# A change to a kernel

A Trainium2 kernel in raw Bass. Each change is traced through the code before it is run; then its result is given, and at the end why.

## The inputs

From the reference program:

~~~python
D_MODEL = 1024
BATCH = 1
SEQ = 256
DEPTH = 1
MLA_HEADS = 8
MLA_NOPE = 64
MLA_ROPE = 32
MLA_QK = MLA_NOPE + MLA_ROPE
MLA_V = 64
MLA_W = MLA_HEADS * MLA_V
MLA_Q_RANK = 256
MLA_KV_RANK = 128
ROPE_THETA = 10000.0
Q_BLOCK = 128
RWKV_HEADS = 8
RWKV_N = 64
RWKV_W = RWKV_HEADS * RWKV_N
DECAY_LORA = 64
AAA_LORA = 64
GATE_LORA = 128
MIX_W = MLA_W + RWKV_W
MLA_IN = MLA_Q_RANK + MLA_KV_RANK + MLA_ROPE
RWKV_IN = 3 * RWKV_W + DECAY_LORA + AAA_LORA + GATE_LORA
IN_W = MLA_IN + RWKV_IN
N_GROUPS = 4
EXPERTS_PER_GROUP = 8
N_EXPERTS = N_GROUPS * EXPERTS_PER_GROUP
TOP_K = 2
D_EXPERT = 256
NORM_EPS = 1e-6
LNX_EPS = 64e-5
DEPTH_2 = 2
A_HEADS = 8
A_NOPE = 64
A_ROPE = 32
A_KV_RANK = 128
A_V_DIM = 64
A_SCALE = (A_NOPE + A_ROPE) ** -0.5
IDX_HEADS = 8
IDX_DIM = 64
TOPK_MAX = 256
B_HEADS = 4
B_QK_DIM = 64
B_V_DIM = 2 * B_QK_DIM
C_HEADS = 16
C_GROUPS = 4
C_HPG = C_HEADS // C_GROUPS
C_DIM = 64
CMP_LEN = 32
CMP_STRIDE = 16
CMP_HIDDEN = 128
SEL_BLOCK = 64
SEL_TOPN = 16
def setup_inputs(seed=0):
    out = dict(first_inputs(seed))
    for name, value in second_inputs(seed + 1).items():
        if name != "x":
            out[name + "_2"] = value
    return out
def setup_inputs(seed=0):
    import zlib
    import numpy as np
    out = dict(_drawn_inputs(seed))
    spreads = {}
    factors = {'g_cq': 3.49,
     'rw_w2': 3.15,
     'rw_k_k': 4.184,
     'rw_k_a': 4.534,
     'rw_lnx_g': 2.893,
     'rw_lnx_b': 3.533,
     'b_group': 5.366,
     'b_expert': 4.38,
     'norm_mix_2': 5.955,
     'norm_ffn_2': 6.47,
     'norm_final_2': 8.102,
     'ev_kv_gain_2': 8.0,
     'ev_lambda_2': 7.837,
     'ev_subln_2': 8.0,
     'od_cmp_pe_2': 15.657}
    for name, (base, spread) in spreads.items():
        noise = np.random.default_rng([zlib.crc32(name.encode()), seed]).standard_normal(out[name].shape)
        drawn = base * np.exp(spread * noise) if base else spread * noise
        out[name] = __import__('jax').numpy.asarray(drawn.astype(out[name].dtype))
    for name, factor in factors.items():
        out[name] = (out[name] * factor).astype(out[name].dtype)
    return out
~~~

## The kernel

This version passes the check below. Parts that the changes do not touch are left out, as marked.

~~~python
import math
from collections import namedtuple
from contextlib import ExitStack
import numpy as np
import concourse.bass as bass
from concourse import mybir
ALU = mybir.AluOpType
ACT = mybir.ActivationFunctionType
AX_X = mybir.AxisListType.X
F32 = mybir.dt.float32
BF16 = mybir.dt.bfloat16
F16 = mybir.dt.float16
I32 = mybir.dt.int32
P = 128
SEQ = 256
TT = SEQ // P
D = 1024
# ... lines 18 to 34 left out
N_GROUPS, PER_GROUP = 4, 8
# ... lines 36 to 76 left out
    before = (i < j).astype(np.float32) - (i < half)
# ... lines 78 to 98 left out
class Link:
    def __init__(self, eng, sem, base=0):
        self.eng, self.sem, self.base, self.n = eng, sem, base, 0
    def __call__(self, ins):
# ... lines 103 to 108 stand in the diff
class Stage:
    def __init__(self, nc, name, names):
        self.nc, self.name, self.names = nc, name, names
    def __enter__(self):
# ... lines 113 to 137 left out
class Projection:
    NAMES = ["gain_in", "w0_in", "w1_in", "recips", "rstd", "normed", "turned", "high_T", "low_T", "hi_ready", "lo_ready", "product",
             "moved", "norm_link"]
    def __init__(self, nc, name, ctx, con, src, gain, w, tiles, y, first, late=None, rooms=None, ready=None):
# ... lines 142 to 151 left out
        self.sT_hi = big_sb("sT_hi", [P, KC, SEQ], F16)
# ... lines 153 to 156 left out
        self.pY = ctx.enter_context(nc.psum_tensor(f"{name}_pY", [P, 2, TT, 512], F32))
    def take(self, sems):
        (self.gain_in, w0_in, w1_in, self.recips, self.rstd, self.normed, self.turned, self.high_T, self.low_T, self.hi_ready,
         self.lo_ready, self.product, self.moved, self.norm_link) = sems
# ... lines 161 to 168 left out
    def high_part(self, act, k):
# ... lines 170 to 174 left out
        else:
            act.wait_ge(self.w_in[k % 2], 16 * (k // 2))
            act.wait_ge(self.product, k - 1)
# ... lines 178 to 184 left out
    def begin_act(self, act):
# ... lines 186 to 204 left out
        for c in range(KC):
            act.wait_ge(self.turned, c // 2 + 1)
            self.nc.scalar.activation(self.sT_hi[:, c, :], self.pT[:, c // 2, c % 2 * SEQ:(c % 2 + 1) * SEQ], ACT.Copy,
                                      scale=self.gcol[:, c:c + 1]).then_inc(self.high_T, 1)
        self.high_part(act, 1)
    def begin_dve(self, dve):
# ... lines 211 to 214 left out
        for c in range(KC):
            dve.wait_ge(self.high_T, c // 2 * 2 + 2)
            self.nc.vector.scalar_tensor_tensor(self.sT_lo[:, c, :], self.pT[:, c // 2, c % 2 * SEQ:(c % 2 + 1) * SEQ],
                                                self.gcol[:, c:c + 1], self.sT_hi[:, c, :], ALU.mult,
# ... lines 219 to 247 left out
    def multiply(self, pe, k):
        n, slot = self.tiles[k][1], k % 2
        pe.wait_ge(self.hi_ready, k + 1)
        if k >= 2:
            pe.wait_ge(self.moved, k - 1)
        for term, (x, w) in enumerate(((self.sT_hi, self.w_hi), (self.sT_lo, self.w_hi), (self.sT_hi, self.w_lo))):
            if term == 2:
                pe.wait_ge(self.lo_ready, k + 1)
            for t in range(TT):
                for c in range(KC):
                    if k == 0 and t == 0 and term < 2:
                        pe.wait_ge(self.low_T if term else self.high_T, c + 1)
                    ins = self.nc.tensor.matmul(self.pY[:, slot, t, 0:n], x[:, c, t * P:(t + 1) * P], w[:, slot, c, 0:n],
                                                start=(term == 0 and c == 0), stop=(term == 2 and c == KC - 1),
                                                skip_group_check=True)
        ins.then_inc(self.product, 1)
    def move(self, act, k):
        at, n = self.tiles[k]
        act.wait_ge(self.product, k + 1)
        self.nc.scalar.activation(self.y[:, :, at:at + n], self.pY[:, k % 2, :, 0:n], ACT.Copy,
                                  scale=1.0 / W_SCALE).then_inc(self.moved, 1)
LateInputs = namedtuple("LateInputs", "x_in identity_in tile_in early_set squared")
Kept = namedtuple("Kept", "gain pick crowded selects parts marks")
LateInputs = namedtuple("LateInputs", "x_in identity_in tile_in early_set squared")
Kept = namedtuple("Kept", "gain pick crowded selects parts marks")
def pair_of(wt, n):
    return wt[:, n].rearrange("p c n -> p (c n)")[:, 0:2 * D].rearrange("p (c n) -> p c n", c=2)
def out_swiglu(nc, name, con, oT, w_out, wt, pairs_in, gain, n_blocks, w_gate, w_up, w_down, x, xn, start=(), last=None):
# ... lines 276 to 278 left out
    with ExitStack() as ctx:
# ... lines 280 to 293 left out
        pY = ctx.enter_context(nc.psum_tensor(f"{name}_pY", [P, TT, D], F32))
# ... lines 295 to 298 left out
        with Stage(nc, name, ["pair2_in", "pair3_in", "gain_in", "wo_hi", "wo_lo", "out_done", "x_added", "x_squares", "x_recips", "x_roots",
# ... lines 300 to 318 left out
            with nc.Block(no_gpsimd_drain=True) as block:
# ... lines 320 to 412 left out
                def _(dve):
# ... lines 414 to 434 left out
                    def add_out(t, n, order):
                        own = x[:, t, n * 512:(n + 1) * 512]
                        dve.wait_ge(out_done, order)
                        nc.vector.scalar_tensor_tensor(own, pY[:, t, n * 512:(n + 1) * 512], 1.0 / W_SCALE, own, ALU.mult,
# ... lines 439 to 475 left out
                    def add_final(t):
                        for n in range(2):
                            own = x[:, t, n * 512:(n + 1) * 512]
                            dve.wait_ge(summed, 2 * t + n + 1)
                            nc.vector.scalar_tensor_tensor(own, pY[:, t, n * 512:(n + 1) * 512], 1.0 / W_SCALE, own, ALU.mult,
# ... lines 481 to 500 left out
                def _(pe):
                    T = nc.tensor
                    def project(t, c, n, term, first, last):
                        source, by = ((oT_hi, wo_hi), (oT_lo, wo_hi), (oT_hi, wo_lo))[term]
                        return T.matmul(pY[:, t, n * 512:(n + 1) * 512], source[:, c, t * P:(t + 1) * P], by[:, c, n * 512:(n + 1) * 512],
                                        start=first, stop=last, skip_group_check=True)
# ... lines 507 to 514 left out
                    def clear(t, n, order):
                        pe.wait_ge(x_added, order)
                        T.matmul(pY[:, t, n * 512:(n + 1) * 512], zeros[:, 0:P], zeros[:], start=True, stop=False, skip_group_check=True)
# ... lines 518 to 528 left out
                    def down_one(s, t, j, half, n, stop):
                        h, w = ((h_hi, wd_hi), (h_hi, wd_lo), (h_lo, wd_hi))[n]
                        at = j * SEQ + t * P
                        return T.matmul(pY[:, t, half * 512:(half + 1) * 512], h[:, s, at:at + P], w[:, s, j, half * 512:(half + 1) * 512],
                                        start=False, stop=stop, skip_group_check=True)
# ... lines 534 to 589 left out
def all_experts(nc, con, keep, w_gate, w_up, w_down, scratch, x, ring, slots, pB, sems, x_summed):
# ... lines 591 to 596 left out
    gain, ident16 = keep.gain, keep.marks[:, 0:P]
# ... lines 598 to 609 left out
    pY = pB[:, 4:8, :].rearrange("p (t h) n -> p t (h n)", t=TT)
# ... lines 611 to 667 left out
    def vector(dve):
# ... lines 669 to 698 left out
        nc.vector.tensor_scalar(wT[:], pY[0:N_EXPERTS, 0, 0:SEQ], 1.0 / W_SCALE, None, ALU.mult).then_inc(wT_out, 1)
# ... lines 700 to 705 left out
        for t, half in X_ORDER:
            own = slice(half * 512, (half + 1) * 512)
            nc.vector.scalar_tensor_tensor(x[:, t, own], pY[:, t, own], 1.0 / W_SCALE, x[:, t, own], ALU.mult, ALU.add)\
                .then_inc(x_summed, 1)
    def tensor(pe):
        def all_sums(start, stop):
            for t in range(TT):
                for h in range(2):
                    ins = nc.tensor.matmul(pY[:, t, h * 512:(h + 1) * 512], zeros[:, 0:P], zeros[:],
                                           start=start, stop=stop, skip_group_check=True)
# ... lines 716 to 727 left out
        def down(e, s, turn):
            pe.wait_ge(down_lo, e + 3)
            pe.wait_ge(hidden_lo, e + 1)
            for t in range(TT):
                for j in range(NJ):
                    at = j * SEQ + t * P
                    for h, w in ((h_hi, wd_hi), (h_hi, wd_lo), (h_lo, wd_hi)):
                        for half in range(2):
                            ins = nc.tensor.matmul(pY[:, t, half * 512:(half + 1) * 512],
                                                   h[:, s, at:at + P],
                                                   w[:, s, j, half * 512:(half + 1) * 512],
                                                   start=False, stop=False, skip_group_check=True)
# ... lines 740 to 742 left out
        for c in range(KC):
            for t in range(TT):
                for n, part in enumerate(keep.parts):
# ... lines 746 to 748 left out
        for t in range(TT):
            ins = nc.tensor.transpose(pY[0:N_EXPERTS, 0, t * P:(t + 1) * P], keep.pick[:, t].rearrange("p g e -> p (g e)"),
# ... lines 751 to 786 left out
def few_experts(nc, con, keep, views, slots, sources, x, h, y, room, small, pB, sems, x_summed, select):
# ... lines 788 to 791 left out
    gain, selects = keep.gain, keep.selects
    ident16 = keep.marks[:, 0:P]
# ... lines 794 to 799 left out
    pY = pB[:, 4:8, :].rearrange("p (t h) n -> p t h n", t=TT)
    GATED, UPPED, DOWNED = 1, 2, 3
    LAST = N_SETS - 1
    weight_sums = pY[:, 1, 1, 0:N_EXPERTS].rearrange("p (g e) -> p g e", e=GROUP)
# ... lines 804 to 815 left out
    def scalar(act):
        for g in range(N_SETS):
# ... lines 818 to 821 left out
            if g == 0:
                for b in range(4):
                    act.wait_ge(slots_turned, b + 1)
                    nc.scalar.activation(
                        into_tokens[:, 2 * b:2 * b + 2, :].rearrange("p g n -> p (g n)"),
                        pY[:, b // 2, b % 2, :], ACT.Copy).then_inc(slots_ready, 1)
# ... lines 828 to 838 left out
    def vector(dve):
# ... lines 840 to 847 left out
        def add_half(half):
            for t in range(TT):
                dve.wait_ge(summed, TT * half + t + 1)
                into = x[:, t, half * 512:(half + 1) * 512]
                nc.vector.tensor_tensor(into, into, pY[:, t, half, :], ALU.add).then_inc(x_summed, 1)
# ... lines 853 to 855 left out
        pick = keep.pick.rearrange("p t g e -> p t (g e)")
# ... lines 857 to 882 left out
    def tensor(pe):
        ident = con["identity"]
        def gather(g):
            for b in range(2):
                for c in range(4 * b, 4 * b + 4):
                    for t in range(TT):
                        for n, part in enumerate(keep.parts):
# ... lines 890 to 902 left out
        def turn_slots():
            for n in range(N_SETS):
                if n == N_SETS - 2:
                    pe.wait_ge(weighted, 1)
                for t in range(TT):
                    at = (n % 2) * SEQ + t * P
                    ins = nc.tensor.matmul(pY[:, n // 4, n // 2 % 2, at:at + P], selects[:, t, n * P:(n + 1) * P],
# ... lines 910 to 944 left out
        def scatter(g, half):
            pe.wait_ge((y_left, y_right)[half], g + 1)
            for t in range(TT):
                ins = nc.tensor.matmul(pY[:, t, half, :], into_tokens[:, g, t * P:(t + 1) * P], y[:, half * 512:(half + 1) * 512],
                                       start=(g == 0), stop=(g == LAST), skip_group_check=True)
# ... lines 950 to 1006 left out
FIRST_TILES = [(MLA_IN + 3 * RW_W, 256), (0, Q_RANK), (Q_RANK, KV_RANK + MLA_ROPE)] + \
# ... lines 1008 to 1010 left out
class FirstTiles:
    def __init__(self, stack, nc, ring, more, keep):
# ... lines 1013 to 1030 left out
        room = Room(keep)
# ... lines 1032 to 1034 left out
        self.rooms = {"xn": early, "w_hi": later, "w_lo": later, "sT_hi": later, "sT_lo": Room(keep[:, 2048:3072])}
        self.sT = tuple(Room(keep[:, n * 1024:(n + 1) * 1024]).take([P, KC, SEQ], F16) for n in range(2))
# ... lines 1037 to 1071 left out
def first_in(nc, con, x, w, m, wt, tokens, shift_in, low, marks, positions, identity, late):
    W0, A0, K_K = range(3)
    n_tiles = len(FIRST_TILES)
    shift_of = [0, 3, 4]
    scale = MLA_QK ** -0.5
    with ExitStack() as ctx:
        sb = lambda n, s, d=F32: ctx.enter_context(nc.sbuf_tensor("fi_" + n, s, d))
        pr = Projection(nc, "in1", ctx, con, x, w["g_mix"], w["w_in"], FIRST_TILES, m.feat, (wt, None), rooms=m.rooms)
# ... lines 1080 to 1099 left out
        with Stage(nc, "in1", Projection.NAMES + side) as sems:
# ... lines 1101 to 1122 left out
            with nc.Block(no_gpsimd_drain=True) as block:
                @block.sync
                def _(sp):
                    def shift(j):
                        sp.wait_ge(pr.moved, j + 1)
# ... lines 1128 to 1137 left out
                    for k in range(2, n_tiles):
# ... lines 1139 to 1143 left out
                    for j in range(n_tiles - 4, n_tiles):
                        shift(j)
                @block.gpsimd
                def _(pool):
# ... lines 1148 to 1150 left out
                    for n, (into, source) in enumerate(early):
                        nc.gpsimd.dma_start(into, source, allow_slow_non_contiguous=n == 0).then_inc(early_in, 16)
                    nc.gpsimd.dma_start(m.mu[:, lora_part:], mixing[:, lora_part:]).then_inc(mu_in, 16)
                    for into, source in rows:
                        nc.gpsimd.dma_start(into, source, allow_slow_non_contiguous=True).then_inc(rows_in, 16)
# ... lines 1156 to 1161 stand in the diff
                    pool.wait_ge(rest_in, 16 * len(rest))
                    link(nc.gpsimd.tensor_copy(low[:, 0, :], con["identity"]))
                    link(nc.gpsimd.tensor_copy(low[:, 1, :], con["diagonal"]))
                    link(nc.gpsimd.tensor_copy(marks[:, 0:P], con["identity"]))
                    link(nc.gpsimd.tensor_copy(marks[:, P:3 * P], con["counting"]))
                @block.scalar
                def _(act):
# ... lines 1169 to 1187 left out
                    for k in range(n_tiles):
                        if 1 <= k < n_tiles - 1:
# ... lines 1190 to 1241 left out
                def _(dve):
# ... lines 1243 to 1300 left out
                    for k in range(n_tiles):
                        if 1 <= k < n_tiles - 1:
# ... lines 1303 to 1310 left out
                        if k == 2:
                            dve.wait_ge(pr.moved, 2)
# ... lines 1313 to 1316 left out
                        if k == 3:
                            dve.wait_ge(pr.moved, 3)
# ... lines 1319 to 1366 left out
                def _(pe):
                    ident = con["identity"]
                    T = nc.tensor
                    def lora(t):
                        for which, bank in ((W0, (2, 1)[t]), (A0, (3, 2)[t])):
                            T.matmul(sc[:, bank, :], con["counting"][0:1, P:2 * P], m.row[0:1, which, :], start=True, stop=False,
                                     skip_group_check=True)
                        pe.wait_ge(lora_out, 1)
                        T.matmul(sc[:, (2, 1)[t], :], loraT[0:64, t, 0, :], m.lora[0:64, 0, :], start=False, stop=True,
                                 skip_group_check=True)
                        T.matmul(sc[:, (3, 2)[t], :], loraT[64:P, t, 0, :], m.lora[64:P, 0, :], start=False, stop=True,
                                 skip_group_check=True).then_inc(lora_done, 1)
# ... lines 1379 to 1385 left out
                    for k in range(n_tiles):
                        pr.multiply(pe, k)
                        if k == 2:
                            pe.wait_ge(pr.low_T, KC)
                            pe.wait_ge(pr.moved, 2)
# ... lines 1391 to 1394 left out
                        if k == 3:
# ... lines 1396 to 1404 left out
                            pe.wait_ge(pr.moved, 3)
# ... lines 1406 to 1431 left out
                            ins.then_inc(k_made, 1)
                        if k == 7:
                            pe.wait_ge(v_out, 1)
                            for u in range(PAIR_UNITS):
                                for t in range(TT):
# ... lines 1437 to 1442 stand in the diff
            "xt_half", "half_done", "half_out", "last_done", "final_x", "cleared", "r_done", "rhs_ready", "u_done", "u_ready",
            "z_done", "z_ready", "y_done", "recips", "y_roots", "vlink"]
TAIL_NAMES = ["router_in", "gains_made", "wo0_in", "wo1_in", "wo_hi", "wo_lo", "mla_scaled", "rw_done", "mix_turned", "sT_hi_out", "sT_lo_out",
              "out_done", "x_added", "x_squares", "x_recips", "x_roots", "normed", "xn_turned", "xT_left", "xT_right", "routed",
              "centred", "gap", "gate_exps", "experts_chosen", "counted", "xn_hi", "xn_lo", "flag_set", "x_summed", "end_squares", "end_recips",
              "end_roots"]
V_LEVELS = 2
def first_mix(nc, con, m, out, low, shifted, x, wt, w, ring, views, slots, expert, h, scratch, keep, start):
# ... lines 1451 to 1458 left out
    with ExitStack() as ctx:
# ... lines 1460 to 1471 left out
        pB = ctx.enter_context(nc.psum_tensor("rw_pB", [P, 8, 512], F32))
        wide = lambda n: work[:, n * TT * RW_W:(n + 1) * TT * RW_W].rearrange("p (t n) -> p t n", t=TT)
        decay, undo, before, tmp = (wide(n) for n in range(4))
# ... lines 1475 to 1491 left out
        P_BANK, O_BANK = (0, 1), (2, 3)
# ... lines 1493 to 1504 left out
        sT_hi, sT_lo = m.sT
# ... lines 1506 to 1514 left out
        xn_hi16, xn_lo16 = keep.parts
# ... lines 1516 to 1524 left out
        with Stage(nc, "rw", RW_NAMES + TAIL_NAMES + ["few_" + n for n in FEW_NAMES] + ["moe_" + n for n in MOE_NAMES]) as sems:
# ... lines 1526 to 1533 left out
            def select(t, lo, hi):
# ... lines 1535 to 1539 left out
                return nc.vector.tensor_tensor(keep.selects[:, tiles, lo * CAP:hi * CAP].rearrange(kinds[1], n=CAP),
                                               at_place[:, tiles, lo:hi].unsqueeze(len(shape) - 1).broadcast_to(shape),
                                               ids.broadcast_to(shape), ALU.is_equal)
            few = few_experts(nc, con, keep, views, slots, expert, x, h, few_y[:], Room(m.spare), small, pB, few_sems, x_summed, select)
            every_expert = all_experts(nc, con, keep, *expert, scratch, x, ring, slots, pB, moe_sems, x_summed)
            def if_few(eng):
                eng.wait_ge(flag_set, 1)
                return eng.value_load(keep.crowded[:], min_val=0, max_val=1)
            (heads_turned, k_out, qr_out, v_scaled, scored, least, exped, probs_turned, probs_left, probs_right, summed, placed,
             mla_squares, mla_recips, mla_roots, v_mixed, kk_recips, kk_roots,
             sums, ends, exps, carried, fed, turned, out_a, small_done, small_out, off_v, off_p, x_new, xt_new, w_done,
             w_out, x_done, pair_done, pair_out, masked, xt_half, half_done, half_out, last_done, final_x, cleared, r_done,
             rhs_ready, u_done, u_ready, z_done, z_ready, y_done, recips, y_roots, vlink) = sems
            with nc.Block(no_gpsimd_drain=True) as block:
                @block.sync
                def _(sp):
# ... lines 1556 to 1563 left out
                    sp.dma_start(keep.gain[:], cols(w["g_ffn"])).then_inc(router_in, 16)
# ... lines 1565 to 1608 left out
                def _(pe):
# ... lines 1610 to 1674 left out
                    def read_v(t, bank, which, stop):
                        for h in range(RW_H):
                            ins = T.matmul(pB[:, bank, hs(h)], AEBF[:, t * RW_H + h, which * P:(which + 1) * P], v[:, t, hs(h)],
                                           start=(h == 0), stop=stop, skip_group_check=True)
                        return ins
                    def from_state(bank, which):
                        for j in range(HP):
                            ins = T.matmul(pB[:, bank, j * P:(j + 1) * P], turned4[:, HP + j, which * P:(which + 1) * P], Z[:, j, :],
                                           start=False, stop=True, skip_group_check=True)
# ... lines 1684 to 1688 left out
                    def read_u(t):
                        for h in range(RW_H):
                            ins = T.matmul(pB[:, Y_BANK[t], hs(h)], AEBF[:, t * RW_H + h, P:2 * P], U[:, t, hs(h)],
                                           start=False, stop=True, skip_group_check=True)
                        ins.then_inc(y_done, 1)
                    def score(u):
# ... lines 1695 to 1697 left out
                        for i in range(2):
                            own = into[:, i, 0:NCOL].rearrange("p (a k) -> p a k", k=P)[:, 0:3:2, :]
                            T.matmul(own, low[:, 0, :], low[:, 1, :].unsqueeze(1).broadcast_to([P, 2, P]), start=True, stop=False,
                                     skip_group_check=True)
                        for t, c0, nk in SPAN:
                            for i in range(2):
                                T.matmul(into[:, i, c0:c0 + nk], m.qnT[half(i), u, t * P:(t + 1) * P], m.knT[half(i), u, 0:nk],
                                         start=False, stop=False, skip_group_check=True)
                        for t, c0, nk in SPAN:
                            for i in range(2):
                                group, h = divmod(2 * u + i, 4)
                                own = slice(32 * h, 32 * h + 32)
                                ins = T.matmul(into[:, i, c0:c0 + nk], m.qrT[own, group, t * P:(t + 1) * P], m.krT[own, group, 0:nk],
                                               start=False, stop=True, skip_group_check=True)
# ... lines 1712 to 1722 left out
                    def add_values(u):
# ... lines 1724 to 1729 left out
                        for n, (t, kb) in enumerate(((0, 0), (1, 0), (1, 1))):
                            for i in range(2):
                                at = t * P + i * MLA_V
                                ins = T.matmul(pB[:, O_BANK[u % 2], at:at + MLA_V], ET[:, u % 2, i, n * P:(n + 1) * P],
                                               m.v[:, kb, u * P + i * MLA_V:u * P + (i + 1) * MLA_V], start=(n == 0 and i == 0),
                                               stop=(n != 1), skip_group_check=True)
# ... lines 1736 to 1747 left out
                    for bank, at in ((Z_DECAY, 0), (Z_RATE, P)):
                        for t in range(TT):
# ... lines 1750 to 1754 left out
                            for h in range(t * HP // 2, (t + 1) * HP // 2):
                                for n in range(TT):
                                    ins = T.matmul(ends_at[:, h:h + 1], sig[:, n, h * P:(h + 1) * P], con["decay_ends"][:, n:n + 1],
                                                   start=(n == 0), stop=(n == TT - 1), skip_group_check=True)
                    ins.then_inc(ends, 1)
                    pe.wait_ge(k_out, 2)
                    pe.wait_ge(qr_out, 1)
# ... lines 1762 to 1767 stand in the diff
                        if u == 0:
                            pe.wait_ge(exps, 6)
                        turn_probs(u)
                        if u > 0:
                            add_values(u - 1)
                    add_values(PAIR_UNITS - 1)
                    pe.wait_ge(placed, PAIR_UNITS)
                    turn(0)
                    pe.wait_ge(out_a, HP)
# ... lines 1777 to 1799 left out
                    for j in range(HP):
                        ms = slice(j * P, (j + 1) * P)
                        T.matmul(pB[:, S_BANK, ms], kd[:, 0, ms], v[:, 0, ms], start=(j == 0), stop=False, skip_group_check=True)
# ... lines 1803 to 1806 left out
                    for j in range(HP):
                        ms = slice(j * P, (j + 1) * P)
                        ins = T.matmul(pB[:, S_BANK, ms], bd[:, 0, ms], U[:, 0, ms], start=False, stop=True, skip_group_check=True)
# ... lines 1810 to 1832 left out
                    def multiply(t, c, half_no, term, first, last):
                        source, by = ((sT_hi, m.wo_hi), (sT_lo, m.wo_hi), (sT_hi, m.wo_lo))[term]
                        return T.matmul(pB[:, O_HALVES[t][half_no], :], source[:, c, t * P:(t + 1) * P],
                                        by[c][:, half_no * 512:(half_no + 1) * 512], start=first, stop=last, skip_group_check=True)
# ... lines 1837 to 1879 left out
                    earlier, every = keep.marks[:, P:2 * P], keep.marks[:, 2 * P:3 * P]
# ... lines 1881 to 1885 left out
                                           stop=(i == len(terms) - 1))
                    ins.then_inc(counted, 1)
                    held = if_few(pe)
                    with pe.If(held < 1):
# ... lines 1890 to 1895 stand in the diff
                    def exps_of(u):
                        act.wait_ge(least, u + 1)
                        if u >= 2:
                            act.wait_ge(probs_turned, u - 1)
# ... lines 1900 to 1906 left out
                    def right(u):
                        act.wait_ge(probs_turned, u + 1)
                        if u >= 2:
                            act.wait_ge(summed, u - 1)
                        copy(ET[:, u % 2, 1, :], pB[:, P_BANK[1], 0:NCOL]).then_inc(probs_right, 1)
                    def decays(t):
                        act.wait_ge(sums, TT + t + 1)
                        nc.scalar.activation(decay[:, t, :], pB[:, Z_DECAY[t], :], ACT.Exp, scale=-DECAY).then_inc(exps, 1)
                        nc.scalar.activation(undo[:, t, :], pB[:, Z_DECAY[t], :], ACT.Exp, scale=DECAY).then_inc(exps, 1)
                        nc.scalar.activation(before[:, t, :], pB[:, Z_RATE[t], :], ACT.Exp, scale=-DECAY).then_inc(exps, 1)
# ... lines 1917 to 1927 left out
                    copy(m.qrT.rearrange("p u n -> p (u n)"), pB[:, QR_BANK, :], -scale).then_inc(qr_out, 1)
                    act.wait_ge(ends, 1)
                    nc.scalar.activation(carry[:], ends_at, ACT.Exp, scale=-DECAY).then_inc(carried, 1)
                    decays(0)
                    decays(1)
# ... lines 1933 to 1941 stand in the diff
                            copy(A64[:, t].rearrange("p (m e) c -> p m e c", e=2)[:, :, e, :], small_of(t, e)).then_inc(small_out, 1)
                    for u in range(HP):
                        act.wait_ge(turned, u + 1)
                        copy(turned4[:, u, :], pB[:, TURN_BANKS[u], :]).then_inc(out_a, 1)
                    small(0)
# ... lines 1947 to 1994 left out
                    def high_T(t, n, order):
                        act.wait_ge(mix_turned, order)
                        copy(quad(sT_hi, t, n), chunks(turned_bank[t, n])).then_inc(sT_hi_out, 1)
# ... lines 1998 to 2047 left out
                def _(dve):
# ... lines 2049 to 2119 left out
                    def place(u):
# ... lines 2121 to 2124 left out
                        vec.tensor_tensor(out[:, :, u * P:(u + 1) * P].rearrange("p t (i d) -> p t i d", i=2),
                                          pB[:, O_BANK[at], 0:2 * P].rearrange("p (t i d) -> p t i d", t=TT, i=2),
                                          rden[:, u].unsqueeze(3).broadcast_to(shape), ALU.mult).then_inc(placed, 1)
                    def feed(t):
                        dve.wait_ge(exps, 3 * (t + 1))
                        vec.tensor_tensor(rd[:, t], r[:, t], decay[:, t], ALU.mult)
                        vec.tensor_tensor(kkd[:, t], kkd[:, t], before[:, t], ALU.mult)
                        vec.tensor_tensor(bd[:, t], bd[:, t], undo[:, t], ALU.mult)
                        link(vec.tensor_tensor(kd[:, t], k[:, t], undo[:, t], ALU.mult))
                        dve.sem_inc(fed, 1)
# ... lines 2135 to 2148 left out
                    smallest(1)
                    for u in range(PAIR_UNITS):
                        if u + 2 < PAIR_UNITS:
                            smallest(u + 2)
# ... lines 2153 to 2161 stand in the diff
                    vec.tensor_scalar(wo_gain[:], m.mla_gain, W_SCALE, None, ALU.mult).then_inc(gains_made, 1)
                    start_small(0)
                    start_small(1)
                    for n in range(1, V_LEVELS):
# ... lines 2166 to 2214 left out
                    def low_T(t, n, order):
                        dve.wait_ge(sT_hi_out, order)
                        vec.scalar_tensor_tensor(quad(sT_lo, t, n), chunks(turned_bank[t, n]), 1.0, quad(sT_hi, t, n), ALU.mult,
# ... lines 2218 to 2262 left out
                    groups, pick = logits[:, :, 0:N_GROUPS], keep.pick
# ... lines 2264 to 2282 left out
                    vec.tensor_scalar(keep.crowded[:], fullest[0:1, :], float(CAP), None, ALU.is_gt).then_inc(flag_set, 1)
# ... lines 2284 to 2304 left out
EVEN_TILES = [(768, 248), (1016, 248), (1264, 248), (512, 256), (0, 256), (256, 256)] + \
# ... lines 2306 to 2314 left out
def even_in(nc, con, x, xn, norm, w_in, y, first, e, low, kv_gain, w_uk, w_uv, lam, subln):
    n_tiles = len(EVEN_TILES)
    with ExitStack() as ctx:
        sb = lambda n, s: ctx.enter_context(nc.sbuf_tensor("ei_" + n, s, F32))
        pr = Projection(nc, "in2", ctx, con, x, norm, w_in, EVEN_TILES, y, first, ready=xn)
# ... lines 2320 to 2334 left out
        with Stage(nc, "in2", Projection.NAMES + side) as sems:
# ... lines 2336 to 2339 left out
            with nc.Block(no_gpsimd_drain=True) as block:
# ... lines 2341 to 2344 left out
                def _(pool):
# ... lines 2346 to 2354 left out
                    pool.wait_ge(pr.moved, 8)
                    rope(link, nc.gpsimd, part(1512, 8, 64), r64, tmpg)
                    pool.sem_inc(qb_roped, 1)
                    pool.wait_ge(pr.moved, 10)
# ... lines 2359 to 2361 left out
                def _(act):
# ... lines 2363 to 2365 left out
                    for k in range(n_tiles):
                        if 1 <= k < n_tiles - 1:
# ... lines 2368 to 2424 left out
                def _(dve):
# ... lines 2426 to 2442 left out
                    for k in range(n_tiles):
                        if 1 <= k < n_tiles - 1:
                            pr.low_part(dve, k + 1)
                        if k == 1:
                            dve.wait_ge(pr.moved, 1)
# ... lines 2448 to 2461 left out
                        if k == 3:
                            dve.wait_ge(pr.moved, 3)
# ... lines 2464 to 2469 left out
                        if k == 5:
                            dve.wait_ge(pr.moved, 4)
# ... lines 2472 to 2484 left out
                def _(pe):
# ... lines 2486 to 2492 left out
                    for k in range(n_tiles):
# ... lines 2494 to 2553 left out
def even_attention(nc, con, y, e, low, outT, start):
    units = 8
    with ExitStack() as ctx:
# ... lines 2557 to 2570 left out
        with Stage(nc, "ea", ["less_ready", "rooted", "spread_out", "sums", "lam_exps", "scored", "least", "exped", "weighed", "probs_turned", "probs_left",
# ... lines 2572 to 2575 left out
            with nc.Block(no_gpsimd_drain=True) as block:
# ... lines 2577 to 2581 left out
                def _(act):
                    def exps(u):
# ... lines 2584 to 2592 left out
                    def right(u):
                        act.wait_ge(probs_turned, u + 1)
                        if u >= 2:
                            act.wait_ge(summed, u - 1)
                        nc.scalar.activation(ET[:, u % 2, 1, :], pT[:, 1, 0:NCOL], ACT.Copy).then_inc(probs_right, 1)
# ... lines 2598 to 2603 left out
                    exps(0)
                    exps(1)
                    for u in range(units):
                        if u + 2 < units:
                            exps(u + 2)
# ... lines 2609 to 2613 left out
                        if not is_diff(u):
                            right(u)
# ... lines 2616 to 2689 left out
                def _(pe):
                    ident = con["identity"]
                    def score(u):
# ... lines 2693 to 2695 left out
                        for i in range(2):
                            if is_diff(u):
                                into = pS[:, at, i, 0:NCOL].rearrange("p (a k) -> p a k", k=P)[:, 0:3:2, :]
                                nc.tensor.matmul(into, low[:, 0, :], low[:, 1, :].unsqueeze(1).broadcast_to([P, 2, P]),
                                                 start=True, stop=False, skip_group_check=True)
                            else:
                                nc.tensor.matmul(pS[:, at, i, 0:NCOL], low[:, 0, :], e.chosen[:], start=True, stop=False,
                                                 skip_group_check=True)
                        qT, kT, n = (e.qbT, e.kbT, u) if is_diff(u) else (e.qnT, e.knT, u - 4)
                        for t, c0, nk in SPAN:
                            for i in range(2):
                                own = slice(i * 64, (i + 1) * 64)
                                ins = nc.tensor.matmul(pS[:, at, i, c0:c0 + nk], qT[own, n, t * P:(t + 1) * P],
                                                       kT[own, n, 0:nk], start=False, stop=is_diff(u), skip_group_check=True)
                        if not is_diff(u):
                            for t, c0, nk in SPAN:
                                for i in range(2):
                                    group, h = divmod(2 * n + i, 4)
                                    own = slice(32 * h, 32 * h + 32)
                                    ins = nc.tensor.matmul(pS[:, at, i, c0:c0 + nk], e.qrT[own, group, t * P:(t + 1) * P],
                                                           e.krT[own, 0:nk], start=False, stop=True, skip_group_check=True)
# ... lines 2717 to 2727 left out
                    def add_values(u):
# ... lines 2729 to 2736 left out
                        for kb, c0, nq in ((0, 0, SEQ), (1, P, P)):
                            if is_diff(u):
                                ins = nc.tensor.matmul(pO[:, u % 2, c0:c0 + nq], y[:, kb, 2536 + u * P:2536 + (u + 1) * P],
                                                       ET[:, u % 2, 0, kb * SEQ:kb * SEQ + nq], start=(kb == 0),
                                                       stop=(kb == 1), skip_group_check=True)
                            else:
                                for i in range(2):
                                    own = slice(i * 64, (i + 1) * 64)
                                    at = (u - 4) * P + i * 64
                                    ins = nc.tensor.matmul(pO[own, u % 2, c0:c0 + nq], e.v[:, kb, at:at + 64],
                                                           ET[:, u % 2, i, kb * SEQ:kb * SEQ + nq], start=(kb == 0),
                                                           stop=(kb == 1), skip_group_check=True)
# ... lines 2749 to 2751 left out
                    for u in range(units):
# ... lines 2753 to 2755 left out
                        if u == 6:
                            pe.wait_ge(squared, 1)
                            pe.wait_ge(exped, 7)
                            for n in range(8):
                                ins = nc.tensor.matmul(pS[:, 0, 0, n:n + 1], sq[:, n // 2, n % 2 * P:(n % 2 + 1) * P],
                                                       con["counting"][:, P:P + 1], start=True, stop=True,
                                                       skip_group_check=True)
# ... lines 2763 to 2773 left out
ODD_TILES = [(1024, 256), (1280, 256), (0, 256), (256, 256), (512, 256), (768, 256), (1536, 256), (2048, 256),
# ... lines 2775 to 2783 left out
def odd_in(nc, con, x, norm, w_in, y, first, o, pe_emb, w1, w2):
    n_tiles = len(ODD_TILES)
    n_cols = C_G * PER_G + 1
    with ExitStack() as ctx:
        sb = lambda n, s: ctx.enter_context(nc.sbuf_tensor("oi_" + n, s, F32))
        pr = Projection(nc, "in3", ctx, con, x, norm, w_in, ODD_TILES, y, first)
# ... lines 2790 to 2801 left out
        with Stage(nc, "in3", Projection.NAMES + side) as sems:
# ... lines 2803 to 2806 left out
            with nc.Block(no_gpsimd_drain=True) as block:
# ... lines 2808 to 2811 left out
                def _(pool):
# ... lines 2813 to 2822 left out
                    pool.wait_ge(pr.moved, 7)
                    rope(link, nc.gpsimd, part(1536), r64, tmpg)
                    pool.sem_inc(ks_roped, 1)
                    pool.wait_ge(pr.moved, 8)
# ... lines 2827 to 2829 left out
                def _(act):
# ... lines 2831 to 2836 left out
                    for k in range(n_tiles):
                        if 1 <= k < n_tiles - 1:
                            pr.high_part(act, k + 1)
                        if k == 2:
                            act.wait_ge(pr.moved, 2)
# ... lines 2842 to 2880 left out
                def _(dve):
                    link = Link(dve, vlink)
                    pr.begin_dve(dve)
                    for k in range(n_tiles):
                        if 1 <= k < n_tiles - 1:
                            pr.low_part(dve, k + 1)
                        if k == 1:
                            dve.wait_ge(pr.moved, 1)
# ... lines 2889 to 2897 left out
                        if 3 <= k <= 6:
                            dve.wait_ge(pr.moved, k)
# ... lines 2900 to 2917 left out
                def _(pe):
# ... lines 2919 to 2927 left out
                    for k in range(n_tiles):
# ... lines 2929 to 2971 left out
def sparse_attention(nc, con, y, o, low, outT, start):
# ... lines 2973 to 2975 left out
    with ExitStack() as ctx:
# ... lines 2977 to 2995 left out
        with Stage(nc, "nsa", ["scored", "least", "exped", "weighed", "probs_turned",
# ... lines 2997 to 3000 left out
            with nc.Block(no_gpsimd_drain=True) as block:
# ... lines 3002 to 3006 left out
                def _(act):
                    def exps(u):
# ... lines 3009 to 3018 left out
                    def right(u):
                        act.wait_ge(probs_turned, u + 1)
                        if u >= 2:
                            act.wait_ge(summed, u - 1)
                        nc.scalar.activation(ET[:, u % 2, 1, :], pT[:, 1, 0:NCOL], ACT.Copy).then_inc(probs_right, 1)
# ... lines 3024 to 3027 left out
                    exps(0)
                    exps(1)
                    for u in range(units):
# ... lines 3031 to 3034 left out
                        if u + 2 < units:
                            exps(u + 2)
                        if u >= 3 and u % 2:
                            high((u - 3) // 2)
                        right(u)
# ... lines 3040 to 3116 left out
                def _(pe):
                    ident = con["identity"]
                    def score(u):
# ... lines 3120 to 3122 left out
                        for i in range(2):
                            into = pS[:, u % 2, i, 0:NCOL].rearrange("p (a k) -> p a k", k=P)[:, 0:3:2, :]
                            nc.tensor.matmul(into, low[:, 0, :], low[:, 1, :].unsqueeze(1).broadcast_to([P, 2, P]),
                                             start=True, stop=False, skip_group_check=True)
                        for t, c0, nk in SPAN:
                            for i in range(2):
                                own = slice(i * C_DIM, (i + 1) * C_DIM)
                                ins = nc.tensor.matmul(pS[:, u % 2, i, c0:c0 + nk], qT[own, n, t * P:(t + 1) * P],
                                                       kT[own, b, n // per_group, 0:nk], start=False, stop=True,
                                                       skip_group_check=True)
# ... lines 3133 to 3165 left out
                    for n in range(PAIRS):
                        for t in range(TT):
                            at = (t * PAIRS + n) * 2 * CMP_KEYS
                            ins = nc.tensor.matmul(pT[:, 0, at:at + 2 * CMP_KEYS], qT[:, n, t * P:(t + 1) * P],
                                                   kcT[:, n // per_group].rearrange("p i k -> p (i k)"), start=True, stop=True,
                                                   skip_group_check=True)
# ... lines 3172 to 3190 left out
def hybrid_kernel(nc, a, out):
# ... lines 3192 to 3195 left out
    scratch = nc.dram_tensor("expert_rows", [N_EXPERTS, SEQ], F32, kind="Internal").ap()
    with ExitStack() as ctx:
# ... lines 3198 to 3204 left out
        low = ctx.enter_context(nc.sbuf_tensor("low", [P, 2, P], BF16))
# ... lines 3206 to 3213 left out
        with ExitStack() as inner:
            sbi = lambda n, s, d=F32: inner.enter_context(nc.sbuf_tensor(n, s, d))
# ... lines 3216 to 3221 left out
            marks = sbi("marks", [P, 3 * P], F16)
            keep = Kept(sbi("moe_gain", [P, KC]), sbi("pick", [P, TT, N_GROUPS, PER_GROUP]), sbi("crowded", [1, 1], I32), selects, parts, marks)
            with ExitStack() as few:
# ... lines 3225 to 3229 left out
                with ExitStack() as layer1:
# ... lines 3231 to 3236 left out
                    first_mix(nc, con | more, m, mix, low, (arrived_of["shift"], 4 * 3 * 16), x, wt, w, ring, views, slots, expert, h,
                              scratch, keep, start=tile_loads("in2", w["ev_w_in_2"], EVEN_TILES))
# ... lines 3239 to 3252 left out
        with ExitStack() as odd:
            mixT = tuple(odd.enter_context(nc.sbuf_tensor(f"mixT_{n}", [P, PAIRS, SEQ], F16)) for n in ("hi", "lo"))
            with ExitStack() as inner:
                sbi = lambda n, s, d=F32: inner.enter_context(nc.sbuf_tensor(n, s, d))
# ... lines 3257 to 3287 left out
~~~

## The check

Each version is built for the chip and then run in the instruction-level simulator with its race detector on. The run must end, and the outputs must be finite and agree with the reference within bounds. A version can fail by a data race, a semaphore race, a deadlock, NaN or inf, wrong values, a read of memory that it has not written, or a refusal by the build. The simulator fills memory that was never written with NaN and refuses most reads of bytes that still belong to an earlier tile.

## Change 1, to the kernel above

~~~diff
--- before.py
+++ after.py
@@ -103,6 +103,9 @@
         self.n += 1
         ins.then_inc(self.sem, 1)
         self.eng.wait_ge(self.sem, self.base + self.n)
+def stream(pe, into, still, moving, n):
+    for _ in range(n):
+        pe.matmul(into, still, moving, start=True, stop=True, skip_group_check=True)
 def wait_alone(eng, passed, sem, value):
     eng.wait_ge(sem, value)
     eng.sem_inc(passed, 1)
@@ -1156,6 +1159,7 @@
                     pool.wait_ge(mixed, 1)
                     for into, source in more:
                         nc.gpsimd.dma_start(into, source, allow_slow_non_contiguous=True).then_inc(more_in, 16)
+                    pool.wait_ge(pr.product, 5)
                     for into, source in rest:
                         nc.gpsimd.dma_start(into, source, allow_slow_non_contiguous=True).then_inc(rest_in, 16)
                     pool.wait_ge(identity_in, 16)
@@ -1437,6 +1441,8 @@
                                     at = u % 2 * SEQ + t * P
                                     ins = T.transpose(sc[:, 1 + u // 2, at:at + P], m.qn[:, t, u * P:(u + 1) * P], ident)
                             ins.then_inc(qn_turned, 1)
+                    pe.wait_ge(pr.moved, n_tiles - 1)
+                    stream(T, pr.pY[:, 1, 0, :].rearrange("p (c s) -> p c s", s=SEQ), pr.sT_hi[:, 0, 0:P], pr.sT_hi[:, 0:2, :], 11)
 RW_NAMES = ["heads_turned", "k_out", "qr_out", "v_scaled", "scored", "least", "exped", "probs_turned", "probs_left",
             "probs_right", "summed", "placed", "mla_squares", "mla_recips", "mla_roots", "v_mixed", "kk_recips", "kk_roots", "sums", "ends", "exps", "carried", "fed", "turned", "out_a", "small_done",
             "small_out", "off_v", "off_p", "x_new", "xt_new", "w_done", "w_out", "x_done", "pair_done", "pair_out", "masked",
@@ -1762,6 +1768,8 @@
                     score(0)
                     pe.wait_ge(carried, 1)
                     score(1)
+                    stream(T, pB[:, O_BANK[1], :].rearrange("p (a k) -> p a k", k=P), low[:, 0, :],
+                           low[:, 1, :].unsqueeze(1).broadcast_to([P, 4, P]), 6)
                     for u in range(PAIR_UNITS):
                         if u + 2 < PAIR_UNITS:
                             score(u + 2)
@@ -1890,6 +1898,7 @@
                         few.tensor(pe)
                     with pe.If(held > 0):
                         every_expert.tensor(pe)
+                    stream(T, pB[:, 0, 0:3 * P], keep.marks[:, 0:P], keep.marks[:], 15)
                 @block.scalar
                 def _(act):
                     copy = lambda o, i, scale=1.0: nc.scalar.activation(o, i, ACT.Copy, scale=scale)
@@ -1933,9 +1942,9 @@
                     exps_of(0)
                     exps_of(1)
                     for u in range(PAIR_UNITS):
+                        right(u)
                         if u + 2 < PAIR_UNITS:
                             exps_of(u + 2)
-                        right(u)
                     def small(t):
                         act.wait_ge(small_done, t + 1)
                         for e in range(2):
@@ -2153,9 +2162,10 @@
                         left(u)
                         if u > 0:
                             place(u - 1)
-                        if 0 < u <= TT:
-                            feed(u - 1)
+                        if u == 1:
+                            feed(0)
                     place(PAIR_UNITS - 1)
+                    feed(1)
                     dve.wait_ge(router_in, 5 * 16)
                     for lo, n, part_of in ((0, N_GROUPS, router[:, 0, :, 0:N_GROUPS]), (N_GROUPS, N_EXPERTS, router[:, 1])):
                         vec.tensor_tensor(router_g[:, :, lo:lo + n], part_of, keep.gain[:].unsqueeze(2).broadcast_to([P, KC, n]), ALU.mult)
~~~

### Trace

1. The diff, hunk by hunk.
 - `stream(pe, into, still, moving, n)`: new helper, n matmuls with `start=True, stop=True`, no wait and no increment.
 - `first_in` gpsimd: new `pool.wait_ge(pr.product, 5)` before the `rest` loads.
 - `first_in` PE end: `pe.wait_ge(pr.moved, n_tiles - 1)`, then 11 matmuls into `pr.pY[:, 1, 0, :]` from `pr.sT_hi`.
 - `first_mix` PE: 6 matmuls into `pB[:, O_BANK[1], :]` from `low`, after `score(1)` and before the unit loop.
 - `first_mix` PE end: 15 matmuls into `pB[:, 0, 0:3 * P]` from `keep.marks`, after the two `If` blocks.
 - `first_mix` ACT: `right(u)` moves before `exps_of(u + 2)`.
 - `first_mix` DVE: `feed(1)` moves from iteration u = 2 to after `place(PAIR_UNITS - 1)`.

2. The helper. Each call with `start=True` clears the bank's written bits over the quadrants of its output and overwrites the named columns. M is 128 in all three uses, so all four quadrants are hit. Nothing in the helper orders the writes against other engines; that is left to waits, a drain or a barrier outside it.

3. `pool.wait_ge(pr.product, 5)`. `product` is raised once per `multiply(k)`, so 5 is met after k = 4. Could PE need `rest` before then? A PE, ACT or DVE wait on `rest_in` before tile 4 would close a cycle. The printed lines show `rest_in` waited only by Pool itself; the other engines' waits around k = 2 and k = 3 are left out. The printed part shows no cycle.

4. Stream in `first_in`. Which tile is in slot 1? MLA_IN = 416 and RWKV_IN = 1792, so IN_W = 2208. The first three tiles take 256, 256 and 160 columns, leaving 1536. The code has a branch at `k == 7`, so there are at least eight tiles; six of 256 make nine, consistent with the other tile lists. Then `n_tiles - 1` is 8, tile 8 sits in slot 0, and tile 7, the last in slot 1, is covered by `moved` >= 8. `move(8)` reads slot 0, which is another pair of banks. The slot-1 bank is free. The output view is `[P, 2, 256]`, 512 fp32, one bank; the moving operand is `[P, 2, 256]` F16 and the stationary one `[P, 128]`. `sT_hi` was complete before tile 0 finished (`high_T` is waited up to KC). This closes on the nine-tile count.

5. ACT order. The old order was exps(u+2), right(u). Now `right(0)` waits `probs_turned` >= 1. PE in trip 0 does `score(2)`, waits `exps` >= 6, then `turn_probs(0)`. `exps_of(0)`, `exps_of(1)` and both `decays` precede on ACT, so those are available. For u = 2, `right(2)` waits `summed` >= 1, raised by `add_values(0)` in PE trip 1, which needs the copies of unit 0 already made. `right(3)` waits `summed` >= 2, from PE trip 2. `exps_of(3)` now follows `right(1)`, waiting `least` >= 4 and `probs_turned` >= 2; PE's trip 1 issues `score(3)` before `turn_probs(1)`, and DVE issues `smallest(3)` early in its trip 1. No cycle appears in the printed waits.

6. `feed(1)`. It waits `exps` >= 6, already met, and raises `fed` once more. PE in the printed unit loop waits on `exps` and, after it, on `placed` >= PAIR_UNITS before `turn(0)`. The second `fed` comes after the last `placed` on DVE, and the last place needs only `add_values(3)`, which PE issues before any later turn. `Link` counts in issue order and is unaffected. Closed.

7. Stream in `first_mix`, before the loop. Operands: `O_BANK = (2, 3)`, so the output is the whole of bank 3, viewed `[P, 4, 128]`; `low` is BF16 and is already the operand of `score`. Legal. The question is whether bank 3 is idle at this point. Printed ACT lines:
 - `nc.scalar.activation(carry[:], ends_at, ...).then_inc(carried, 1)`, then `decays(0)`, `decays(1)`;
 - `decays(t)` reads `pB[:, Z_DECAY[t], :]` twice and `pB[:, Z_RATE[t], :]` once, raising `exps` by 3.
 So four full banks, `Z_DECAY[0..1]` and `Z_RATE[0..1]`, hold sums that ACT reads after `carried`. PE waits `carried` >= 1, issues `score(1)`, and waits `exps` >= 6 only inside trip 0, before `turn_probs(0)`.

8. Which banks are the Z banks? Their values are in left-out lines, so derive them. `score(0)` and `score(1)` each fill two banks (`into[:, i, ...]`, i = 0, 1) and are issued with no printed wait on `exps`. They cannot lie on an unread Z bank, since `start=True` would overwrite it. With P banks 0 and 1 and O banks 2 and 3 in use while two units of scores are live, the scores take 4 to 7. The four Z banks must then be 0, 1, 2 and 3. That also accounts for the `exps` >= 6 wait: it protects the first writes into the P and O banks. Bank 3 is one of the Z banks.

9. Run it. After `carried` reaches 1, ACT starts `decays(0)` and then `decays(1)`, six activations of 512 columns. PE issues `score(1)` and six matmuls into bank 3 with no wait in between on `exps` or anything later. ACT's read of bank 3 is at `exps` 1 to 6, and no edge links it to the stream. By the ACT page each such activation costs well over 400 ns; the Trainium skill's "PSUM — Partial Sum Buffer" also states that a TensorE write and a ScalarE read of one bank and quadrant at once raise a collision, and that accesses must be guarded by bank. `carried` is raised before the read and cannot serve as the guard. If the stream lands first, the sums are also replaced by products of `low`, and the decays are wrong.

10. Final stream. Bank 0 columns 0 to 383. On the few path the last `scatter` waits `y_left` and `y_right`, so its sources are out of PSUM; on the full path the last `down` waits `hidden_lo`. X additions read `pY`, banks 4 to 7. Whether ACT or DVE uses bank 0 for the closing squares is left out. Nothing printed conflicts.

11. Ranking. The fault in steps 7 to 9 is on every schedule an unordered pair of accesses to bank 3, PE writing and ACT reading, so a race detector should meet it before any value is compared. The other hunks close on printed lines, save those resting on left-out lines in steps 3 and 10. The expected first failure is the data race in `first_mix`.

Verdict before the run: it fails with a data race (chance of passing: 7 in 100).

### Result

The version failed with a data race.

~~~text
PsumBankConflict: PSUM bank conflict (core 0): PE WRITE(rw_pB) and the earlier Activation READ(rw_pB) both use PSUM bank 3, partitions 0-31, and nothing orders them: the earlier instruction is Activation instruction #77 and engine PE is only synchronized with Activation instructions through #71.
Prior Instruction I-4149 : ACT Activation out=[dt.float32@ring_set+2560:[[32768, 128], [1, 512]]] in=[dt.float32@rw_pB_set+1536:[[4096, 128], [1, 512]], 0, -0.6065306597126334, 0] func=ActivationFunctionType.Exp  update:S[rw_exps]++1
Current Instruction I-1469 :  PE Matmult out=[dt.float32@rw_pB_set+1536:[[4096, 128], [1, 512]]] in=[dt.bfloat16@low_set+128:[[256, 128], [0, 4], [1, 128]], dt.bfloat16@low_set:[[256, 128], [1, 128]]] start_tensor_calc=True stop_tensor_calc=True tile_size=(128, 128) tile_position=(0, 0) 
~~~

## Trying a fix

Steps 7 to 9 found it: ACT #77 is the sixth `decays` activation, reading bank 3 of `rw_pB`, while `carried` covers ACT only through #71. The `O_BANK[1]` stream needs `exps` >= 6 ahead of it; a wait there keeps all six matmuls.

~~~diff
--- before.py
+++ after.py
@@ -1769,4 +1769,5 @@
                     pe.wait_ge(carried, 1)
                     score(1)
+                    pe.wait_ge(exps, 6)
                     stream(T, pB[:, O_BANK[1], :].rearrange("p (a k) -> p a k", k=P), low[:, 0, :],
                            low[:, 1, :].unsqueeze(1).broadcast_to([P, 4, P]), 6)
~~~

The sixth increment of `exps` comes with the completion of ACT #77, so the wait orders every decay read before the stream. ACT issues `decays(0)` and `decays(1)` ahead of `exps_of(0)`, and their printed waits use sums that PE has likely made before `score(0)`, so no cycle is expected. The later wait for 6 stays harmless. The remaining risk is the final stream on bank 0, whose last readers stand partly in left-out lines. Chance of passing: 88 in 100.

The patched version passed the check.

The pass confirms that a wait for `exps` at 6 orders the decay reads before the stream; the patched version was not run on a chip. The patch cures the fault and keeps every hunk. The same wait in trip 0 is now redundant. That #71 is `carry`, and so #77 the sixth activation, is likely, not printed; the forecast's sums before `score(0)` also rest on left-out lines.

## Why change 1 failed

The rule is in the Trainium skill's "PSUM — Partial Sum Buffer": engines must be ordered per bank and quadrant. Before the change, `pe.wait_ge(exps, 6)` in trip 0 stood above the first printed later write of that bank by PE, in `add_values(1)`; the stream was put above it. That page measures a collision for a TensorE write beside a ScalarE read, so a chip could be harmed too (not run).

The trace in hindsight. The forecast was right, and steps 7 to 9 decided it. Step 8 rested on left-out lines: it placed the Z banks in 0 to 3 by elimination, and the message confirms bank 3 only. Step 9 left the read between `exps` 1 and 6; the message makes it likely the sixth. Steps 3, 4 and 10 rested on left-out lines too. The patched version keeps the `product` wait, both other streams and the two reorderings, so its pass supports them together in the simulator, none of them alone.

To carry over. When matmuls are added into a PSUM bank ahead of its usual first write, check which engine still reads that bank's previous contents and whether the wait for the last such read stands above the new instructions, rather than one raised before the reads begin.
